# A change to a kernel

A Trainium2 kernel in Tile. Each change is traced through the code before it is run; then its result is given, and at the end why.

## The inputs

From the reference program:

~~~python
D_MODEL = 1024
BATCH = 1
SEQ = 256
DEPTH = 2
GRID_W = 64
CTX_LEN = 256
CHUNK = 128
A_GROUP_DIM = 128
A_GROUPS = D_MODEL // A_GROUP_DIM
D_A = A_GROUPS * A_GROUP_DIM
R_HEADS = 4
R_QK_DIM = D_MODEL // 8
R_V_DIM = D_MODEL // 4
D_RQK = R_HEADS * R_QK_DIM
D_RV = R_HEADS * R_V_DIM
D_IN = 2 * D_A + 2 * D_RQK + 2 * D_RV + 2 * D_MODEL
KV_START = 2 * D_A + D_RQK
KV_END = KV_START + D_RQK + D_RV
ROPE_BASE = 10000.0
MOE_GROUPS = 4
EXPERTS_PER_GROUP = 8
N_EXPERTS = MOE_GROUPS * EXPERTS_PER_GROUP
TOP_K = 2
EXPERT_FF = D_MODEL // 2
MOE_BLOCK = 128
EPS = 1e-6
kernel_name = 'hybrid_sgu_retention_hmoe_dit'
_drawn_inputs = setup_inputs
def setup_inputs(seed: int = 0) -> dict:
    key = jax.random.key(seed)
    ks = jax.random.split(key, 24)
    f32 = jnp.float32
    d = D_MODEL
    def nrm(k, shape, s):
        return jax.random.normal(k, shape, f32) * s
    base_logit = jnp.log(2.0 ** (5.0 + jnp.arange(R_HEADS, dtype=f32)) - 1.0)
    return {
        'x': nrm(ks[0], (BATCH, SEQ, d), 1.0),
        'c': nrm(ks[1], (BATCH, d), 1.0),
        'ctx': nrm(ks[2], (BATCH, CTX_LEN, d), 1.0),
        'c_ctx': nrm(ks[3], (d,), 1.0),
        'w_ada': nrm(ks[4], (DEPTH, d, 6 * d), 0.5 * d ** -0.5),
        'b_ada': nrm(ks[5], (DEPTH, 6 * d), 0.02),
        'g_mix': 1.0 + nrm(ks[6], (DEPTH, d), 0.02),
        'g_ffn': 1.0 + nrm(ks[7], (DEPTH, d), 0.02),
        'w_in': nrm(ks[8], (DEPTH, d, D_IN), d ** -0.5),
        'w_s': nrm(ks[9], (DEPTH, A_GROUPS, CHUNK, CHUNK), CHUNK ** -0.5),
        'b_s': 1.0 + nrm(ks[10], (DEPTH, A_GROUPS, CHUNK), 0.02),
        'g_sgu': 1.0 + nrm(ks[11], (DEPTH, D_A), 0.02),
        'decay_logit': base_logit + nrm(ks[12], (DEPTH, 2, R_HEADS), 0.1),
        'w_pa': nrm(ks[13], (DEPTH, D_A, d), D_A ** -0.5),
        'w_pb': nrm(ks[14], (DEPTH, D_RV, d), D_RV ** -0.5),
        'w_out': nrm(ks[15], (DEPTH, d, d), d ** -0.5),
        'w_group': nrm(ks[16], (DEPTH, d, MOE_GROUPS), d ** -0.5),
        'b_group': nrm(ks[17], (DEPTH, MOE_GROUPS), 0.01),
        'w_erouter': nrm(ks[18], (DEPTH, d, N_EXPERTS), d ** -0.5),
        'b_erouter': nrm(ks[19], (DEPTH, N_EXPERTS), 0.01),
        'w1': nrm(ks[20], (DEPTH, N_EXPERTS, d, EXPERT_FF), d ** -0.5),
        'w3': nrm(ks[21], (DEPTH, N_EXPERTS, d, EXPERT_FF), d ** -0.5),
        'w2': nrm(ks[22], (DEPTH, N_EXPERTS, EXPERT_FF, d), EXPERT_FF ** -0.5),
        'g_final': 1.0 + nrm(ks[23], (d,), 0.02),
    }
def setup_inputs(seed=0):
    import zlib
    import numpy as np
    out = dict(_drawn_inputs(seed))
    spreads = {}
    factors = {'g_mix': 4.774,
     'g_ffn': 3.173,
     'b_s': 5.356,
     'g_sgu': 8.0,
     'b_group': 8.0,
     'b_erouter': 6.847,
     'g_final': 2.905}
    for name, (base, spread) in spreads.items():
        noise = np.random.default_rng([zlib.crc32(name.encode()), seed]).standard_normal(out[name].shape)
        drawn = base * np.exp(spread * noise) if base else spread * noise
        out[name] = jnp.asarray(drawn.astype(out[name].dtype))
    for name, factor in factors.items():
        out[name] = (out[name] * factor).astype(out[name].dtype)
    return out
~~~

## The kernel

This version passes the check below. Parts that the changes do not touch are left out, as marked.

~~~python
import math
from contextlib import ExitStack
import numpy as np
import concourse.bass as bass
import concourse.tile as tile
from concourse import mybir
from concourse.masks import make_identity
from concourse._compat import with_exitstack
F32 = mybir.dt.float32
F32R = mybir.dt.float32r
BF16 = mybir.dt.bfloat16
I32 = mybir.dt.int32
# ... lines 13 to 17 left out
P = 128
D = 1024
KD = D // P
NX = 256
# ... lines 22 to 24 left out
DV = 256
# ... lines 26 to 29 left out
FF = 512
CAP = 64
NBLK = EXPERTS + 16
EPS = 1e-6
U0, VA0, Q0, K0, V0, GR0, GA0, GB0 = 0, 1024, 2048, 2560, 3072, 4096, 5120, 6144
# ... lines 35 to 41 stand in the diff
AHEAD = (4, 3)
@with_exitstack
def hybrid_kernel(
    ctx: ExitStack,
    tc: tile.TileContext,
    x_d, c_d, ctx_d, cctx_d, w_ada, b_ada, g_mix, g_ffn, w_in, w_s, b_s, g_sgu, decay,
    w_pa, w_pb, w_out, w_group, b_group, w_erouter, b_erouter, w1, w3, w2, g_final, rot_d, out_d,
    dump=None,
):
    nc = tc.nc
    depth = w_in.shape[0]
    V, S, G, T = nc.vector, nc.scalar, nc.gpsimd, nc.tensor
    const = ctx.enter_context(tc.tile_pool(name="const", bufs=1))
    u4 = ctx.enter_context(tc.tile_pool(name="u4", bufs=30))
    wp = ctx.enter_context(tc.tile_pool(name="wp", bufs=3))
    a4 = ctx.enter_context(tc.tile_pool(name="a4", bufs=7))
    t2 = ctx.enter_context(tc.tile_pool(name="t2", bufs=7))
    sm = ctx.enter_context(tc.tile_pool(name="sm", bufs=1))
    ps = ctx.enter_context(tc.tile_pool(name="ps", bufs=8, space=PSUM))
    dr = ctx.enter_context(tc.tile_pool(name="dr", bufs=1, space=DRAM))
    ctx.enter_context(tc.manual_schedule(engines={mybir.EngineType.PE, mybir.EngineType.SP}))
    cnt = [0]
    def nm(s):
        cnt[0] += 1
        return f"{s}_{cnt[0]}"
    def bank():
        return ps.tile([P, 512], F32, tag="mm", name=nm("mm"))
    def t2t(shape=(P, 512), dt=F32):
        return t2.tile(list(shape), dt, tag="t2", name=nm("t2"))
    def a4t(shape=(P, D), dt=F32):
        return a4.tile(list(shape), dt, tag="a4", name=nm("a4"))
    def u4t(shape=(P, D), dt=F32):
        return u4.tile(list(shape), dt, tag="u4", name=nm("u4"))
    def small(shape, dt=F32, tag=None, bufs=2):
        return sm.tile(list(shape), dt, tag=tag, name=nm(tag), bufs=bufs)
    def after(inst, gate):
        if gate is not None:
            tc.add_manual_dep(inst.ins, gate.ins.name,
                              mybir.DependencyInfo(mybir.DependencyClass.Sync, mybir.DependencyReason.DATA), reason="gate")
# ... lines 81 to 83 left out
    for t in range(4):
        xt = u4t()
        src = x_d[0, t * P:(t + 1) * P] if t < 2 else ctx_d[0, (t - 2) * P:(t - 1) * P]
# ... lines 87 to 97 left out
    G.iota(iota, pattern=[[1, P]], base=0, channel_multiplier=0, allow_small_or_imprecise_dtypes=True)
    after_p = t2t((P, P))
    G.iota(after_p, pattern=[[1, P]], base=0, channel_multiplier=-1, allow_small_or_imprecise_dtypes=True)
    upper = const.tile([P, P], BF16, name="upper")
    V.tensor_scalar(out=upper, in0=after_p, scalar1=0.0, scalar2=None, op0=ALU.is_gt)
# ... lines 103 to 109 left out
    ada_d = [dr.tile([2, 6 * D], F32, name=f"ada{l}") for l in range(depth)]
# ... lines 111 to 137 left out
        V.tensor_scalar(out=ax, in0=dec, scalar1=-1.0, scalar2=None, op0=ALU.mult)
        V.tensor_tensor(out=ax, in0=ax, in1=dec, op=ALU.min)
        S.activation(yy, ax, AF.Exp)
        V.tensor_scalar(out=ax, in0=yy, scalar1=2.0, scalar2=None, op0=ALU.add)
        V.reciprocal(ax, ax)
        V.tensor_tensor(out=yy, in0=yy, in1=ax, op=ALU.mult)
        V.tensor_tensor(out=ax, in0=yy, in1=yy, op=ALU.mult)
# ... lines 145 to 148 left out
        V.tensor_tensor(out=acc, in0=acc, in1=yy, op=ALU.mult)
        V.tensor_scalar(out=ax, in0=dec, scalar1=0.0, scalar2=None, op0=ALU.min)
        V.scalar_tensor_tensor(out=lgf, in0=acc, scalar=-2.0, in1=ax, op0=ALU.mult, op1=ALU.add)
        V.tensor_scalar(out=lgs[:, 0], in0=lg[:, :, 1], scalar1=-1.0, scalar2=None, op0=ALU.mult)
        V.tensor_scalar(out=lgs[:, 1], in0=lg[:, :, 0], scalar1=float(NX), scalar2=None, op0=ALU.mult)
        V.tensor_scalar(out=lgs[:, 2], in0=lg[:, :, 1], scalar1=float(NX), scalar2=None, op0=ALU.mult)
    def rsqrt(dst, src):
        n = src.shape[-1]
        G.tensor_tensor(out=dst, in0=src, in1=mhalf[:, 0:n], op=ALU.pow)
    def rms_of(ss):
        V.tensor_scalar(out=ss, in0=ss, scalar1=1.0 / D, scalar2=EPS, op0=ALU.mult, op1=ALU.add)
# ... lines 160 to 165 left out
        S.activation(junk, xt, AF.Square, accum_out=ss)
        return rms_of(ss)
    low_by = [V]
    def split_w(raw, shape=(P, 4, 256), view=None):
        hi = wp.tile(list(shape), F32R, tag="whi", name=nm("whi"))
        lo = wp.tile(list(shape), F32R, tag="wlo", name=nm("wlo"))
        rv = raw if view is None else view
        S.activation(hi, rv, AF.Copy)
        low_by[0].tensor_tensor(out=lo, in0=rv, in1=hi.bitcast(F32), op=ALU.subtract)
        return hi, lo
    between = ExitStack()
    background = []
    deferred = []
    ticks = [0]
    def tick():
        ticks[0] += 1
        while deferred and deferred[0][0] <= ticks[0]:
            deferred.pop(0)[1]()
        if background and ticks[0] % (2 if layer[0] else 8):
            background.pop(0)()
    def defer(n, fn):
        deferred.append((ticks[0] + n, fn))
        deferred.sort(key=lambda d: d[0])
    def flush():
        while deferred:
            deferred.pop(0)[1]()
    def keep_busy(n):
        o = bank()
        for _ in range(n):
            T.matmul(o[:, 0:P], lhsT=ident, rhs=iota, start=True, stop=True)
    later = []
    def piece(src, c0, kh):
# ... lines 198 to 203 stand in the diff
            nc.sync.dma_start(raw[:, :, i], w_in[l, kh * 512:(kh + 1) * 512, c0 + h * DK:c0 + (h + 1) * DK].rearrange("(k p) n -> p k n", p=P))
        hi, lo = split_w(raw, (P, 8, 2, 64), raw.rearrange("p k i (f e) -> p (k i) e f", e=2))
        return (hi.rearrange("p (k i) e f -> p k (i e f)", i=2), lo.rearrange("p (k i) e f -> p k (i e f)", i=2))
    def mm3(out, sh, sl, mh, ml, first, last):
        T.matmul(out, lhsT=sh, rhs=mh, start=first, stop=False)
        T.matmul(out, lhsT=sh, rhs=ml, start=False, stop=False)
        return T.matmul(out, lhsT=sl, rhs=mh, start=False, stop=last)
    coming, ready, taken, layer, units = [], [], [0], [0], []
    def pump(n):
        l = layer[0]
        for _ in range(n):
# ... lines 215 to 221 left out
            if 8 <= j < 8 + AHEAD[l] or (tag == "a4" and j < EXPERTS * 12 - 36):
                tl = a4t((P, 2, 512))
            elif tag and tag != "a4" and j < EXPERTS * 12 - 12:
                tl = wp.tile([P, 2, 512], F32, tag=tag, name=nm(tag))
            else:
                tl = u4t((P, 2, 512))
            if i < 8:
                src = (w1, w3)[i % 2][l, e].rearrange("(a p j) f -> p a j f", p=P, j=2)[:, i // 2]
            else:
                src = w2[l, e].rearrange("(s p) n -> p s n", p=P)[:, c]
                tl = tl.rearrange("p a b -> p (a b)")
            nc.sync.dma_start(tl, src)
            units.append(tl)
    def fill(n):
        while len(ready) < n and coming:
            ready.append(coming.pop(0)())
    def take():
        fill(3)
        taken[0] += 1
        pump(PRE[layer[0]][0].get(taken[0] - 1, 0))
        return ready.pop(0)
    def feat_major(jobs):
        os_ = [bank() for _ in jobs]
        for kh in range(2):
            wt = take()
            for o, (f, act, t0, t1) in zip(os_, jobs):
                for k in range(4):
                    ah, al = act[kh * 4 + k]
                    i = mm3(o[:, 0:t1 - t0], wt[0][:, k, f * P:(f + 1) * P], wt[1][:, k, f * P:(f + 1) * P],
# ... lines 251 to 265 stand in the diff
            i = tok_half(jobs, os_, kh)
            tick()
        return os_, i
    def split_act(dst_hi, dst_lo, src, eng=None):
        S.activation(dst_hi, src, AF.Copy)
        (eng or G).tensor_tensor(out=dst_lo, in0=src, in1=dst_hi.bitcast(F32), op=ALU.subtract)
    def ada_bias(l, v):
        b = t2t((P, 256))
        G.memset(b, 0.0)
        nc.sync.dma_start(b[0:P:32, :], b_ada[l, v * D:(v + 1) * D].rearrange("(j n) -> j n", j=4))
        return b
    raws, nexts = [], []
    def ada_raw(l, v, k, alloc=u4t):
        raw = alloc((P, 4, 256))
        nc.sync.dma_start(raw, w_ada[l, k * P:(k + 1) * P, v * D:(v + 1) * D].rearrange("p (j n) -> p j n", j=4))
        return raw
    HALF = D // 2
# ... lines 283 to 288 left out
    def ada_first(c):
        o = bank()
        units_ = []
        def load():
            k = len(units_)
            raw = u4t((P, 2, HALF))
            nc.sync.dma_start(raw, w_ada[0, k * P:(k + 1) * P, 0:2 * D].rearrange("p (v n) -> p v n", v=2)[:, :, c * HALF:(c + 1) * HALF])
            units_.append(raw)
# ... lines 297 to 302 left out
        def finish(b):
            r = t2t((P, 256))
            V.tensor_tensor(out=r, in0=o[:, 0:256], in1=b, op=ALU.add)
            o2 = bank()
            for c_ in range(2):
                T.transpose(o2[:, c_ * P:(c_ + 1) * P], r[:, c_ * P:(c_ + 1) * P], ident)
            for i in range(2):
                for v in range(2):
                    src = o2[:, 0:256].rearrange("p (b v j i) -> p b v j i", b=2, v=2, j=2)[:, :, v, :, i].rearrange("p b j -> p j b")
                    dst = mods[0][:, i, v, c * 4:c * 4 + 4].rearrange("p (j b) -> p j b", j=2)
                    if v == 0:
                        V.tensor_copy(dst, src)
                    else:
                        gc = gcol[:, 0, c * 4:c * 4 + 4].rearrange("p (j b) -> p j b", j=2)
                        V.scalar_tensor_tensor(out=dst, in0=src, scalar=1.0, in1=gc, op0=ALU.add, op1=ALU.mult)
        return load, step, finish
    def ada_steps(l, v):
        streams = 1 if l == depth - 1 and v > 1 else 2
# ... lines 321 to 327 stand in the diff
                    acc.append((u4t if ticks[0] < 24 else a4t)((P, 4, 256)))
                if k == 0 and i:
                    S.activation(acc[i], raw, AF.Copy, scale=cst[:, k, i:i + 1])
                elif k == 0:
                    V.tensor_scalar(out=acc[i], in0=raw, scalar1=cst[:, k, i:i + 1], scalar2=None, op0=ALU.mult)
                else:
                    V.scalar_tensor_tensor(out=acc[i], in0=raw, scalar=cst[:, k, i:i + 1], in1=acc[i], op0=ALU.mult, op1=ALU.add)
            if k == KD - 1:
                b = ada_bias(l, v)
                defer(2 if ticks[0] < 24 else 1, lambda: finish(b))
        def finish(b):
            o = bank()
# ... lines 340 to 347 left out
            if v < 2 or v == 3:
                defer(1, lambda: columns(r))
            if v == 4:
                g = t2t((P, 256))
                G.memset(g, 0.0)
                nc.sync.dma_start(g[0:P:32, :], g_ffn[l].rearrange("(j n) -> j n", j=4))
                V.scalar_tensor_tensor(out=rv, in0=rv, scalar=1.0, in1=g[:, None, :].to_broadcast([P, streams, 256]), op0=ALU.add, op1=ALU.mult)
            if v > 1:
                for i in range(streams):
                    G.dma_start(ada_d[l][i, v * D:(v + 1) * D].rearrange("(j n) -> j n", j=4), r[0:P:32, i])
        def columns(r):
            o2 = bank()
# ... lines 360 to 363 left out
            if v == 3 and l == 0:
                defer(1, lambda: router_const(l))
# ... lines 366 to 373 left out
    def ada_planned(vectors):
        for l, v in vectors:
            background.extend(ada_steps(l, v))
            nexts.extend((l, v, k) for k in range(KD))
    ada_planned([(0, v) for v in range(2, 6)] + [(1, v) for v in range(4)])
    rc = const.tile([P, 2, 36], F32, name="rc")
    def router_const(l):
        for i in range(1 if l == depth - 1 else 2):
            o = bank()
# ... lines 383 to 386 left out
    def load_small():
        nc.sync.dma_start(dec, decay.rearrange("l d h -> (l d h)").partition_broadcast(P))
    def load_router(l):
        nc.sync.dma_start(wr[:, :, 32:36], w_group[l].rearrange("(k p) n -> p k n", p=P))
        nc.sync.dma_start(wr[:, :, 0:32], w_erouter[l].rearrange("(k p) n -> p k n", p=P))
        for i in range(2):
            nc.sync.dma_start(rc[:, i, 32:36], b_group[l].partition_broadcast(P))
            nc.sync.dma_start(rc[:, i, 0:32], b_erouter[l].partition_broadcast(P))
    def row_everywhere(tl):
        for hh in range(2):
            o = bank()
            T.matmul(o, lhsT=ones32[0:1, 0:1].to_broadcast([1, P]), rhs=tl[0:1, hh * 512:(hh + 1) * 512], start=True, stop=True)
            S.activation(tl[:, hh * 512:(hh + 1) * 512], o, AF.Copy)
    def load_gating(l):
# ... lines 401 to 404 left out
        nc.sync.dma_start(bsb, b_s[l].rearrange("g p -> (g p)").partition_broadcast(P).rearrange("q (g p) -> q g p", g=8))
        def turn():
            for hh in range(2):
                o = bank()
                for g in range(4):
                    T.transpose(o[:, g * P:(g + 1) * P], wsr[:, hh * 4 + g], ident)
# ... lines 411 to 442 stand in the diff
        layer[0], taken[0] = l, 0
        units.clear()
        nt = 2 if last else 4
        nq = nt * P
        ns = nt // 2
        mod = mods[l]
        def normed(ts):
            r = []
            for t in ts:
# ... lines 452 to 454 left out
                r.append(xx)
            return r
        def turned_in(xx):
            xi = [u4t((P, 4, NX)) for _ in range(2)]
            for tt in range(2):
                for hh in range(2):
                    o = bank()
                    for k in range(4):
                        T.transpose(o[:, k * P:(k + 1) * P], xx[tt][:, (hh * 4 + k) * P:(hh * 4 + k + 1) * P], ident)
                    dst = xi[hh][:, :, tt * P:(tt + 1) * P]
                    if hh:
                        S.activation(dst, o.rearrange("p (k n) -> p k n", k=4), AF.Copy)
                    else:
                        V.tensor_copy(dst, o.rearrange("p (k n) -> p k n", k=4))
            return xi
        def modulated(i, xi, hi, lo_, k):
# ... lines 471 to 473 left out
            (G if k % 4 == 3 else V).tensor_tensor(out=lo_, in0=h, in1=hi.bitcast(F32), op=ALU.subtract)
# ... lines 475 to 477 left out
        def modulated_bank(i, o, tl, dst, kp, ways):
            for step in range(3):
                for k, w in ((2 * kp, ways[0]), (2 * kp + 1, ways[1])):
                    src, h, (hi, lo_) = o[:, (k % 2) * NX:(k % 2 + 1) * NX], tl[:, k % 4], dst[k]
# ... lines 482 to 490 left out
                    else:
                        (G if w[2] == "G" else V).tensor_tensor(out=lo_, in0=h, in1=hi.bitcast(F32), op=ALU.subtract)
        if not last:
# ... lines 494 to 504 left out
            hx = []
            for k in range(KD):
                hk = u4t((P, 2, NTOK), F32R)
                hx.append((hk[:, 0], hk[:, 1]))
            def mod_half(i, kh):
                for k in range(kh * 4, kh * 4 + 4):
                    modulated(i, xi[i], *(a[:, i * NX:(i + 1) * NX] for a in hx[k]), k)
            todo_ = list(range(KD))
            def next_step():
                if todo_:
                    k = todo_.pop(0)
# ... lines 516 to 522 left out
            low_by[0] = G
            fill(2)
            low_by[0] = V
            mod_half(1, 0)
            for k in range(KD):
                parts_[1][0]()
                if k == 3:
# ... lines 530 to 542 stand in the diff
            defer(2, gating[2])
            defer(6, load_small)
            defer(22, log_decay)
            defer(8, lambda: load_router(0))
        else:
            def pairs():
                r = []
                for k in range(KD):
                    if k % 2 == 0:
                        hk = u4t((P, 2, 2, NX), F32R)
                    r.append((hk[:, k % 2, 0], hk[:, k % 2, 1]))
                return r
            hx, hc, xc = pairs(), pairs(), []
            os_ = [bank() for _ in range(KD // 2)]
# ... lines 557 to 559 left out
            for kp in range(KD // 2):
                if kp % 2 == 0:
                    tl = u4t((P, 4, NX))
                modulated_bank(0, os_[kp], tl, hx, kp, ("SSV", "SSG") if kp % 2 else ("VVV", "VSV"))
            gating = load_gating(l)
            defer(6, gating[2])
            for i, f in enumerate(rest_of):
                defer(1 + i, f)
            defer(5, lambda: xc.extend(normed((2, 3))))
            def ctx_part(kp):
                if kp % 2 == 0:
                    xc.append(u4t((P, 4, NX)))
                o = bank()
                for tt in range(2):
                    turned_bank(xc, o, kp, tt)
                modulated_bank(1, o, xc[-1], hc, kp, ("SSG", "VSG"))
            for kp in range(KD // 2):
                defer(8 + kp, lambda kp=kp: ctx_part(kp))
            defer(13, between.close)
            defer(14, lambda: load_router(1))
            def ada_rest():
                ada_planned([(1, 4), (1, 5)])
                raws.append(ada_raw(*nexts.pop(0), a4t))
            defer(15, ada_rest)
# ... lines 584 to 590 stand in the diff
            return [lambda k: u[k // 2 * 2][:, k % 2], lambda k: u[k // 2 * 2 + 1][:, k % 2], lambda s: u[8 + s]]
# ... lines 592 to 612 stand in the diff
        vr = small([P, 4], tag="vrstd", bufs=1)
        V.tensor_scalar(out=vr[:, 0:nt], in0=mv[:, 0:nt, 1], scalar1=EPS, scalar2=None, op0=ALU.add)
        rsqrt(vr[:, 0:nt], vr[:, 0:nt])
        for t in range(nt):
            V.tensor_scalar(out=va[t], in0=va[t], scalar1=mv[:, t, 0:1], scalar2=vr[:, t:t + 1],
                            op0=ALU.subtract, op1=ALU.mult)
        def act_tiles():
            r = []
            per = NTOK // nq
            for k in range(KD):
                if k % per == 0:
                    tl = u4t((P, per, 2, nq), F32R)
                r.append((tl[:, k % per, 0], tl[:, k % per, 1]))
            return r
        yT = act_tiles()
        for pc in range(4):
            os_, _ = feat_major(fj)
            gus = []
            for gg in range(2):
                gu = t2t()
                S.activation(gu[:, 0:nq], os_[gg][:, 0:nq], AF.Gelu_apprx_tanh)
                gus.append(gu)
            def gate_u(pc=pc, gus=gus):
                for gg in range(2):
                    g = pc * 2 + gg
                    s = bank()
                    for t in range(nt):
                        T.matmul(s[:, t * P:(t + 1) * P], lhsT=va[t][:, g * P:(g + 1) * P], rhs=wsT[:, g], start=True, stop=True)
# ... lines 641 to 646 left out
                    split_act(yT[g][0], yT[g][1], y[:, 0:nq])
            defer(1, gate_u)
        mg = []
        for pc in range(4):
            if pc == 2:
                rd = u4t((P, 4, NX))
                nc.sync.dma_start(rd[:, 0:2], rot_d)
                G.iota(rd[:, 2:4], pattern=[[-P, 2], [1, NX]], base=0, channel_multiplier=-1, allow_small_or_imprecise_dtypes=True)
            os_, _ = feat_major(fj)
# ... lines 656 to 660 left out
            os_, _ = feat_major([(f, yT, 0, nq) for f in range(2)])
# ... lines 662 to 669 left out
        for h in range(HEADS):
# ... lines 671 to 679 left out
            os_, _ = feat_major(qkj)
            qk = []
            for i in range(2):
# ... lines 683 to 690 left out
                G.tensor_tensor(out=r[:, 0:NX], in0=tm[:, 0], in1=tm[:, 1], op=ALU.add)
                if n > NX:
                    S.activation(r[:, NX:n], os_[2][:, 0:NX] if last else o[:, NX:n], AF.Copy, scale=f)
                rp = u4t((P, 2, NTOK), F32R)
                split_act(rp[:, 0, 0:n], rp[:, 1, 0:n], r[:, 0:n])
                qk.append(rp)
            vh, vl, yb = u4t((P, 4, DV), F32R), u4t((P, 4, DV), F32R), u4t((P, 4, DV))
            gr = yb[:, 2:4] if last else u4t((P, 4, DV))
            scs = []
            def scores(qk=qk, scs=scs, dself=dself, dcross=dcross):
                for s in range(ns):
                    keys = ((0, dself), (2, dcross)) if s == 0 else ((2, dself),)
                    for j, (k0, dm) in enumerate(keys):
                        o = bank()
                        for kt in range(2):
                            kh, kl = (qk[1][:, part, (k0 + kt) * P:(k0 + kt + 1) * P] for part in range(2))
                            qh, ql = (qk[0][:, part, s * NX:(s + 1) * NX] for part in range(2))
                            mm3(o[:, kt * NX:(kt + 1) * NX], kh, kl, qh, ql, True, True)
                        sc = t2t((P, 2, NX))
                        V.tensor_tensor(out=sc, in0=o.rearrange("p (k n) -> p k n", k=2), in1=dm, op=ALU.mult)
                        scp = u4t((P, 2, 2, NX), F32R)
                        split_act(scp[:, 0], scp[:, 1], sc, V)
                        scs.append(scp)
            def values(scs=scs, yb=yb, vh=vh, vl=vl, gr=gr):
# ... lines 715 to 717 left out
                for s in range(ns):
                    kts = range(4) if s == 0 else range(2)
                    o = bank()
                    for tt in range(2):
                        for kt in kts:
                            sh, sl = (scs[2 * s + kt // 2][:, part, kt % 2, tt * P:(tt + 1) * P] for part in range(2))
                            vk = kt if s == 0 else 2 + kt
                            mm3(o[:, tt * DV:(tt + 1) * DV], sh, sl, vh[:, vk], vl[:, vk], kt == 0, kt == kts[-1])
                    for tt in range(2):
                        V.bn_stats(st[:, 2 * s + tt], o[:, tt * DV:(tt + 1) * DV])
                        V.bn_aggr(mv[:, 2 * s + tt], st[:, 2 * s + tt])
                    V.tensor_scalar(out=rs[:, 2 * s:2 * s + 2], in0=mv[:, 2 * s:2 * s + 2, 1], scalar1=EPS, scalar2=None, op0=ALU.add)
                    rsqrt(rs[:, 2 * s:2 * s + 2], rs[:, 2 * s:2 * s + 2])
                    for tt in range(2):
# ... lines 732 to 737 stand in the diff
                    for t in range(nt):
# ... lines 739 to 753 stand in the diff
            if pc == 0:
                gate_a = gate_a_
            for f in range(2):
                if len(sgb) * nq % 1024 == 0:
                    sgt = u4t((P, 1024 // nq, nq))
                s = sgt[:, len(sgb) % (1024 // nq)]
                S.activation(s, os_[f][:, 0:nq], AF.Sigmoid)
                sgb.append(s)
        mT = []
        for _ in range(ns):
            tls = [u4t((P, 2, 2, NX), F32R) for _ in range(KD // 2)]
            mT.append([(tls[k // 2][:, k % 2, 0], tls[k // 2][:, k % 2, 1]) for k in range(KD)])
# ... lines 766 to 768 left out
        for pc in range(4):
            os_, gate_b = feat_major([(f, yT, 0, nq) for f in range(2)])
            m = [t2t() for _ in range(2)]
# ... lines 772 to 775 left out
            for f in range(2):
                for i in range(ns):
                    split_act(*mT[i][pc * 2 + f], m[f][:, i * NX:(i + 1) * NX], V)
        X = mybir.AxisListType.X
        res = []
        for t in range(nt):
            if l == 0:
                rt = u4t()
                after(nc.sync.dma_start(rt, x_d[0, t * P:(t + 1) * P] if t < 2 else ctx_d[0, (t - 2) * P:(t - 1) * P]), gate_a)
            else:
                rt = xs[t]
            res.append(rt)
        split = nt == 4
        h2 = [u4t() for _ in range(nt)]
        h2h, h2l = {}, {}
        V.memset(lo[:, :, 36:40], LOW)
# ... lines 792 to 794 left out
        ef = small([P, 4, 2], tag="ef", bufs=1)
        wgt = small([P, 4, 2], tag="wgt", bufs=1)
        ssq = small([P, 4, 4], tag="ssq", bufs=1)
        def residual(pc, ts, os_, ms):
            cs = slice(pc * 256, (pc + 1) * 256)
# ... lines 800 to 810 stand in the diff
                for f in range(2):
                    T.transpose(o[:, (2 * j + f) * P:(2 * j + f + 1) * P], h2[t][:, pc * 256 + f * P:pc * 256 + (f + 1) * P], ident)
            r = t2t()
            n = 2 * len(ts) * P
            S.activation(r[:, 0:n], o[:, 0:n], AF.Copy)
            return r
        def logits(pc, ts, r, o):
            for j, t in enumerate(ts):
# ... lines 819 to 821 left out
        def route_piece(pc):
            rs_ = [turned(pc, (2 * i, 2 * i + 1)) for i in range(ns)]
            def rest():
                o = bank()
                for i in range(ns):
                    logits(pc, (2 * i, 2 * i + 1), rs_[i], o)
                ov, lv = o[:, 0:nt * 36], lr[:, 0:nt].rearrange("p t e -> p (t e)")
                if pc == 0:
                    V.tensor_copy(lv, ov)
# ... lines 831 to 841 stand in the diff
            tl = u4t()
            nc.sync.dma_start(tl, ada_d[l][i, 3 * D:4 * D].partition_broadcast(P))
            sh2.append(tl)
        pump(PRE[l][1])
        def out_tile(t, amid=None):
            o = bank()
            for k in range(KD):
                if amid and k in amid:
                    amid[k]()
                ah, al = (a[:, t % 2 * P:(t % 2 + 1) * P] for a in mT[t // 2][k])
                i = mm3(o[:, 0:256], ah, al,
                        wts[k // 4][0][:, k % 4], wts[k // 4][1][:, k % 4], k == 0, k == KD - 1)
            residual(3, [t], [o[:, 0:256]], ms[l, 3])
# ... lines 855 to 859 left out
        def scaled(t):
            S.activation(h2[t], h2[t], AF.Copy, scale=rs4[:, t:t + 1])
            G.tensor_tensor(out=h2[t], in0=h2[t], in1=sh2[t // 2], op=ALU.add)
        def first_part(t):
            h2h[t] = u4t((P, D), F32R)
            S.activation(h2h[t], h2[t], AF.Copy)
        def second_part(t, eng):
            h2l[t] = u4t((P, D), F32R)
# ... lines 868 to 871 left out
        lob = bank()
        tr = {}
        flush()
        def last_turned(t):
            tr[t] = turned(3, (t,))
            final(t)
        def last_logits(t):
            logits(3, (t,), tr[t], lob)
# ... lines 880 to 885 stand in the diff
            elif op[0] == "o":
                gate_c = out_tile(t)
            elif op[0] == "O":
                gate_c = out_tile(t, {2: lambda: last_logits(1), 5: lambda: last_turned(2)})
            elif op[0] == "t":
# ... lines 891 to 895 left out
        if last:
# ... lines 897 to 900 left out
        if split:
            for t in range(nt):
                first_part(t)
            second_part(0, G)
        lrv, lobv = lr[:, 0:nt], lob[:, 0:nt * 36].rearrange("p (t e) -> p t e", e=36)
        V.tensor_tensor(out=lobv, in0=lobv, in1=lrv, op=ALU.add)
        V.tensor_tensor(out=lobv, in0=lobv, in1=rs4[:, 0:nt, None].to_broadcast([P, nt, 36]), op=ALU.mult)
        V.tensor_tensor(out=lo[:, 0:nt, 0:36].rearrange("p (s t) e -> p s t e", t=2), in0=lobv.rearrange("p (s t) e -> p s t e", t=2),
# ... lines 909 to 913 left out
        for t in range(nt):
            V.max(gm[:, t], lo[:, t, 32:40])
        for t in range(nt):
            V.max_index(gi[:, t], gm[:, t], lo[:, t, 32:40])
# ... lines 918 to 920 left out
        V.tensor_tensor(out=goh, in0=iota[:, None, 0:GROUPS].to_broadcast([P, nt, GROUPS]),
                        in1=gf.to_broadcast([P, nt, GROUPS]), op=ALU.is_equal)
        V.tensor_scalar(out=goh, in0=goh, scalar1=-LOW, scalar2=LOW, op0=ALU.mult, op1=ALU.add)
        ein = lr[:, :, 0:EXPERTS]
        V.tensor_tensor(out=ein[:, 0:nt].rearrange("p t (g e) -> p t g e", g=GROUPS),
                        in0=lo[:, 0:nt, 0:32].rearrange("p t (g e) -> p t g e", g=GROUPS),
# ... lines 927 to 935 left out
        for j, dst in ((1, ohp), (0, oh[:, 0:nt, 0])):
            V.tensor_tensor(out=dst, in0=iota[:, None, 0:EXPERTS].to_broadcast([P, nt, EXPERTS]),
                            in1=efp[:, :, j:j + 1].to_broadcast([P, nt, EXPERTS]), op=ALU.is_equal)
        V.tensor_tensor(out=ohs[:, 0:nt], in0=ohp, in1=oh[:, 0:nt, 0], op=ALU.add)
# ... lines 940 to 950 left out
        V.scalar_tensor_tensor(out=far, in0=pp[:, 0:nt * EXPERTS].rearrange("p (t e) -> p t e", e=EXPERTS), scalar=1.0, in1=ohs[:, 0:nt],
                               op0=ALU.add, op1=ALU.mult)
# ... lines 953 to 968 left out
        V.tensor_scalar(out=negm[:, 0:nt], in0=gm[:, 0:nt, 0:1], scalar1=-1.0, scalar2=None, op0=ALU.mult)
# ... lines 970 to 972 left out
        V.tensor_tensor(out=dex[:, 0:nt], in0=em[:, 0:nt, 1:2], in1=em[:, 0:nt, 0:1], op=ALU.subtract)
# ... lines 974 to 1082 left out
        def weighted(o, e2, sw, ys):
            for n in range(2):
                src, w = o[n], sw[n * 64:(n + 1) * 64, e2:e2 + 1]
# ... lines 1086 to 1180 left out
        held = []
# ... lines 1182 to 1184 left out
        for e in range(EXPERTS):
# ... lines 1186 to 1235 left out
            if e == 1:
                for i in range(ns):
                    tl = u4t()
# ... lines 1239 to 1271 left out
        os_ = {(t, hh): collected(*todo, P, t, hh) for hh in range(2) for t in range(2)}
        y10 = t2t()
        S.activation(y10, os_[1, 0], AF.Copy)
        G.tensor_tensor(out=y10, in0=y10, in1=g2[0][:, 0:512], op=ALU.mult)
        G.tensor_tensor(out=res[1][:, 0:512], in0=res[1][:, 0:512], in1=y10, op=ALU.add)
# ... lines 1277 to 1281 left out
        with tc.If(nov > 0):
            with tc.For_i(0, nov, 1):
# ... lines 1284 to 1311 left out
                for wd, m in ((w1, KD), (w3, KD), (w2, 4)):
                    src = wd[l, bass.ds(ev, 1)]
                    q = m // 4
                    src = src.rearrange("o (a p j) n -> p (o a) j n", p=P, j=q)
                    tls = []
                    for i in range(4):
                        tl = u4t((P, q, 1024 // q))
# ... lines 1319 to 1370 left out
def kernel(**inputs):
# ... lines 1372 to 1375 left out
    for name in _INS + ['rotary']:
        a = _rotary_table() if name == 'rotary' else np.ascontiguousarray(inputs[name])
        arrays[f"in_{name}_dram"] = a
        args.append(nc.dram_tensor(f"in_{name}_dram", a.shape, mybir.dt.from_np(a.dtype), kind="ExternalInput").ap())
    args.append(nc.dram_tensor("out_0_dram", (1, NX, D), F32, kind="ExternalOutput").ap())
# ... lines 1381 to 1384 left out
~~~

## The check

Each version is built for the chip and then run in the instruction-level simulator with its race detector on. The run must end, and the outputs must be finite and agree with the reference within bounds. A version can fail by a data race, a semaphore race, a deadlock, NaN or inf, wrong values, a read of memory that it has not written, or a refusal by the build. The simulator fills memory that was never written with NaN and refuses most reads of bytes that still belong to an earlier tile. Tile gives a tile its slot at its first write; tiles of one tag take their slots in the order in which the code first writes them, while other ready work may be reordered; a deadlock over slots is found when the kernel is built.

## Change 1, to the kernel above

~~~diff
--- before.py
+++ after.py
@@ -35,7 +35,7 @@
 LOW = -3.0e38
 PRE = (({29: 1, 52: 1, 55: 1, 57: 1, 60: 1, 62: 2, 64: 1, 68: 2, 76: 1}, 5, 9),
        ({4: 1, 8: 2, 12: 1, 18: 1, 33: 1, 38: 1, 47: 1, 50: 2, 58: 1, 59: 1, 60: 1, 61: 1, 63: 1, 65: 1, 73: 1, 74: 1, 75: 1}, 2, 12))
-HEAD = 3
+VA_FIRST = [(0, 0), (0, 1), (1, 0), (1, 1), (1, 2), (1, 3), (0, 2), (0, 3)]
 RING = (25, 35)
 KEPT = [dict(zip((*range(a, a + 5), *range(b, b + 4)), ("raw", "raw", "raw") + 3 * ("whi", "wlo"))) for a, b in ((12, 19), (24, 29))]
 KEPT[1].update({8: "a4", 9: "a4", 10: "a4"})
@@ -198,6 +198,15 @@
         raw = wp.tile([P, 4, 256], F32, tag="raw", name=nm("raw"))
         nc.sync.dma_start(raw, src[kh * 512:(kh + 1) * 512, c0:c0 + 256].rearrange("(k p) n -> p k n", p=P))
         return (lambda: split_w(raw)) if later else split_w(raw)
+    def piece_wide(src, c0, q):
+        raw = wp.tile([P, 2, 512], F32, tag="raw", name=nm("raw"))
+        nc.sync.dma_start(raw, src[q * 256:(q + 1) * 256, c0:c0 + 512].rearrange("(k p) n -> p k n", p=P))
+        return (lambda: split_w(raw, (P, 2, 512))) if later else split_w(raw, (P, 2, 512))
+    def piece_vg(l, h, q):
+        raw = wp.tile([P, 2, 2, DV], F32, tag="raw", name=nm("raw"))
+        for i, c0 in enumerate((V0, GR0)):
+            nc.sync.dma_start(raw[:, :, i], w_in[l, q * 256:(q + 1) * 256, c0 + h * DV:c0 + (h + 1) * DV].rearrange("(k p) n -> p k n", p=P))
+        return split_w(raw.rearrange("p k i n -> p k (i n)"), (P, 2, 512))
     def piece_qk(l, h, kh):
         raw = wp.tile([P, 4, 2, P], F32, tag="raw", name=nm("raw"))
         for i, c0 in enumerate((Q0, K0)):
@@ -251,15 +260,28 @@
                             ah[:, t0:t1], al[:, t0:t1], kh == 0 and k == 0, kh == 1 and k == 3)
             tick()
         return os_, i
-    def tok_half(jobs, os_, kh, alone=False, between=None):
+    def tok_half(jobs, os_, kh):
         wt = take()
         for o, (act, t0) in zip(os_, jobs):
             for k in range(4):
                 ah, al = act[kh * 4 + k]
-                i = mm3(o, ah[:, t0:t0 + P], al[:, t0:t0 + P], wt[0][:, k], wt[1][:, k], (kh == 0 or alone) and k == 0, (kh == 1 or alone) and k == 3)
+                i = mm3(o, ah[:, t0:t0 + P], al[:, t0:t0 + P], wt[0][:, k], wt[1][:, k], kh == 0 and k == 0, kh == 1 and k == 3)
+        return i
+    def tok_quarter(jobs, os_, q, first, last, between=None):
+        wt = take()
+        for o, (act, t0, n) in zip(os_, jobs):
+            for k in range(2):
+                ah, al = act[q * 2 + k]
+                i = mm3(o[:, 0:n], ah[:, t0:t0 + P], al[:, t0:t0 + P], wt[0][:, k, 0:n], wt[1][:, k, 0:n], first and k == 0, last and k == 1)
             if between:
                 between()
         return i
+    def tok_wide(jobs):
+        os_ = [bank() for _ in jobs]
+        for q in range(4):
+            i = tok_quarter(jobs, os_, q, q == 0, q == 3)
+            tick()
+        return os_, i
     def tok_major(jobs):
         os_ = [bank()[:, 0:256] for _ in jobs]
         for kh in range(2):
@@ -321,7 +343,7 @@
         acc = []
         def step(k):
             raw = raws.pop(0)
-            if nexts:
+            for _ in range(min(len(nexts), (2 if not layer[0] and ticks[0] > 24 else 1) - len(raws))):
                 raws.append(ada_raw(*nexts.pop(0), u4t if ticks[0] < 30 else a4t))
             for i in range(streams):
                 if k == 0:
@@ -411,32 +433,36 @@
                 V.tensor_copy(wsT[:, hh * 4:hh * 4 + 4], o.rearrange("p (g q) -> p g q", g=4))
         return wsT, bsb, turn
     ms = {}
-    def mod_slices(l, pc):
+    def mod_slices(l, pc, gate=None):
         r = []
         for i in range(1 if l == depth - 1 else 2):
             tl = t2t((P, 2, 256))
-            nc.sync.dma_start(tl, ada_d[l][i].rearrange("(v n) -> v n", v=6)[2:5:2, pc * 256:(pc + 1) * 256].partition_broadcast(P))
+            after(nc.sync.dma_start(tl, ada_d[l][i].rearrange("(v n) -> v n", v=6)[2:5:2, pc * 256:(pc + 1) * 256].partition_broadcast(P)), gate)
             r.append(tl)
         return r
     def out_piece(l, pc, kh):
         r = piece(w_out[l], pc * 256, kh)
-        if kh:
+        if kh and pc == 3:
             ms[l, pc] = mod_slices(l, pc)
         return r
+    def out_wide(l, q):
+        r = piece_wide(w_out[l], 0, q)
+        if q > 1:
+            ms[l, q - 2] = mod_slices(l, q - 2)
+        return r
     def plan(l):
-        va_order = [(pc, kh) for pc in range(4) for kh in range(2)]
-        if l == 0:
-            va_order.sort(key=lambda a: (a[0] >= HEAD, a[1] if a[0] < HEAD else a[0], a[0] if a[0] < HEAD else a[1]))
-        for kh, src, cols in ([(kh, w_in, VA0 + pc * 256) for pc, kh in va_order]
-                              + [(kh, w_in, U0 + pc * 256) for pc in range(4) for kh in range(2)]
+        for g, q in (VA_FIRST if l == 0 else [(g, q) for g in range(2) for q in range(4)]):
+            coming.append(lambda g=g, q=q: piece_wide(w_in[l], VA0 + g * 512, q))
+        for kh, src, cols in ([(kh, w_in, U0 + pc * 256) for pc in range(4) for kh in range(2)]
                               + [(kh, w, c0 + pc * 256) for pc in range(4) for w, c0 in ((w_in, GA0), (w_pa, 0)) for kh in range(2)]):
             coming.append(lambda kh=kh, src=src, cols=cols: piece(src[l], cols, kh))
         for h in range(HEADS):
             coming.extend([lambda kh=kh, h=h: piece_qk(l, h, kh) for kh in range(2)])
-            coming.extend([lambda kh=kh, c=c: piece(w_in[l], c, kh) for c in (V0 + h * DV, GR0 + h * DV) for kh in range(2)])
+            coming.extend([lambda q=q, h=h: piece_vg(l, h, q) for q in range(4)])
         coming.extend([lambda kh=kh, c=c: piece(w_in[l], GB0 + c * 256, kh) for c in range(4) for kh in range(2)])
         coming.extend([lambda kh=kh, c=c: piece(w_pb[l], c * 256, kh) for c in range(4) for kh in range(2)])
-        coming.extend([lambda kh=kh, c=c: out_piece(l, c, kh) for c in range(4) for kh in range(2)])
+        coming.extend([lambda q=q: out_wide(l, q) for q in range(4)])
+        coming.extend([lambda kh=kh, c=c: out_piece(l, c, kh) for c in range(2, 4) for kh in range(2)])
     plan(0)
     for l in range(depth):
         last = l == depth - 1
@@ -530,13 +556,17 @@
                     fill(3)
                     ada_first_bias(1)
             first = []
-            for pc in range(HEAD):
-                b2 = [bank() for _ in range(nt // 2)]
-                tok_half([(hx, t * P) for t in range(nt)], [b2[t // 2][:, t % 2 * 256:(t % 2 + 1) * 256] for t in range(nt)], 0, True, next_step)
-                part = u4t((P, 4, 256))
-                for t2_ in range(2):
-                    S.activation(part[:, 2 * t2_:2 * t2_ + 2], b2[t2_].rearrange("p (t n) -> p t n", t=2), AF.Copy)
-                first.append(part)
+            wide = [(hx, t * P, 512) for t in range(nt)]
+            for g in range(2):
+                vo = [bank() for _ in range(nt)]
+                for q in range(2):
+                    tok_quarter(wide, vo, q, q == 0, q == 1 and g == 0, next_step)
+                if g == 0:
+                    for t in range(nt):
+                        if t % 2 == 0:
+                            part = u4t((P, 2, 512))
+                        S.activation(part[:, t % 2], vo[t], AF.Copy)
+                        first.append(part[:, t % 2])
             start.close()
             raws.append(ada_raw(*nexts.pop(0)))
             gating = load_gating(0)
@@ -584,7 +614,8 @@
             defer(20, lambda: router_const(1))
         fj = [(f, hx, 0, nq) for f in range(2)]
         tj = [(hx, t * P) for t in range(nt)]
-        kvj = tj + [(hc, t * P) for t in range(2)] if last else tj
+        tw = [(hx, t * P, 512) for t in range(nt)]
+        vgj = tw + [(hc, t * P, DV) for t in range(2)] if last else tw
         qkj = fj + [(1, hc, 0, NX)] if last else fj
         def expert_weights(e):
             u = units[12 * e:12 * e + 12]
@@ -592,21 +623,23 @@
         wsT, bsb = gating[0:2]
         va = [u4t() for _ in range(nt)]
         lo = small([P, 4, 40], tag="lo", bufs=1)
-        stats = lo.rearrange("p a b -> p (a b)")[:, 0:96].rearrange("p (t c s) -> p t c s", t=4, c=4)
-        for pc in range(4):
-            if not last and pc < HEAD:
-                os_ = [bank()[:, 0:256] for _ in tj]
-                tok_half(tj, os_, 1, True)
-                tick()
-                for t in range(nt):
-                    V.tensor_tensor(out=first[pc][:, t], in0=os_[t], in1=first[pc][:, t], op=ALU.add)
-                os_ = [first[pc][:, t] for t in range(nt)]
+        stats = lo.rearrange("p a b -> p (a b)")[:, 0:48].rearrange("p (t c s) -> p t c s", t=4, c=2)
+        for g in range(2) if last else (1, 0):
+            if last:
+                os_, _ = tok_wide(tw)
             else:
-                os_, _ = tok_major(tj)
+                os_ = vo if g else [bank() for _ in tw]
+                for q in (2, 3):
+                    tok_quarter(tw, os_, q, q == 2 and not g, q == 3)
+                    tick()
+                if not g:
+                    for t in range(nt):
+                        V.tensor_tensor(out=first[t], in0=os_[t], in1=first[t], op=ALU.add)
+                    os_ = first
             for t in range(nt):
-                dst = va[t][:, pc * 256:(pc + 1) * 256]
+                dst = va[t][:, g * 512:(g + 1) * 512]
                 S.activation(dst, os_[t], AF.Gelu_apprx_tanh)
-                V.bn_stats(stats[:, t, pc], dst)
+                V.bn_stats(stats[:, t, g], dst)
         mv = small([P, 4, 2], tag="vmv", bufs=1)
         for t in range(nt):
             V.bn_aggr(mv[:, t], stats[:, t].rearrange("p a b -> p (a b)"))
@@ -732,6 +765,7 @@
                         t = 2 * s + tt
                         V.tensor_scalar(out=yb[:, t], in0=o[:, tt * DV:(tt + 1) * DV], scalar1=mv[:, t, 0:1], scalar2=rs[:, t:t + 1],
                                         op0=ALU.subtract, op1=ALU.mult)
+                        G.tensor_tensor(out=yb[:, t], in0=yb[:, t], in1=gr[:, t], op=ALU.mult)
             def back(h=h, yb=yb):
                 for f in range(2):
                     o = bank()
@@ -739,15 +773,13 @@
                         T.transpose(o[:, t * P:(t + 1) * P], yb[:, t, f * P:(f + 1) * P], ident)
                     split_act(yT[2 * h + f][0], yT[2 * h + f][1], o[:, 0:nq], V)
             defer(1 if h or last else 2, scores)
-            os_, _ = tok_major(kvj)
+            os_, _ = tok_wide(vgj)
             for t in range(4):
-                split_act(vh[:, t], vl[:, t], os_[t], V)
+                split_act(vh[:, t], vl[:, t], os_[t][:, 0:DV], V)
+            for t in range(nt):
+                S.activation(gr[:, t], os_[t][:, DV:2 * DV], AF.Silu)
             defer(1, values)
-            os_, _ = tok_major(tj)
-            for t in range(nt):
-                S.activation(gr[:, t], os_[t], AF.Silu)
-                G.tensor_tensor(out=yb[:, t], in0=yb[:, t], in1=gr[:, t], op=ALU.mult)
-            defer(2, back)
+            defer(3, back)
         sgb = []
         for pc in range(4):
             os_, gate_a_ = feat_major(fj)
@@ -800,11 +832,12 @@
             for t, o in zip(ts, os_):
                 V.tensor_tensor(out=o, in0=o, in1=ms[t // 2][:, 0], op=ALU.mult)
             for t, o in zip(ts, os_):
-                V.tensor_tensor(out=res[t][:, cs], in0=res[t][:, cs], in1=o, op=ALU.add)
+                done = V.tensor_tensor(out=res[t][:, cs], in0=res[t][:, cs], in1=o, op=ALU.add)
             for t, o in zip(ts, os_):
                 (G if pc < 3 else V).tensor_tensor(out=h2[t][:, cs], in0=res[t][:, cs], in1=ms[t // 2][:, 1], op=ALU.mult)
             for t, o in zip(ts, os_):
                 S.activation(o, res[t][:, cs], AF.Square, accum_out=ssq[:, t, pc:pc + 1])
+            return done
         def turned(pc, ts):
             o = bank()
             for j, t in enumerate(ts):
@@ -831,11 +864,17 @@
                 else:
                     V.tensor_tensor(out=lv, in0=lv, in1=ov, op=ALU.add)
             return rest
-        for pc in range(3):
-            os_, _ = tok_major([(mT[t // 2], t % 2 * P) for t in range(nt)])
-            residual(pc, range(nt), os_, ms[l, pc])
-            if pc < 2:
-                defer(1, lambda pc=pc: defer(1, route_piece(pc)))
+        os_, _ = tok_wide([(mT[t // 2], t % 2 * P, 512) for t in range(nt)])
+        for pc in range(2):
+            done = residual(pc, range(nt), [o[:, pc * 256:(pc + 1) * 256] for o in os_], ms[l, pc])
+            if pc == 0:
+                ms[l, 2] = mod_slices(l, 2, done)
+        waiting = []
+        defer(1, lambda: waiting.append(route_piece(0)))
+        defer(2, lambda: waiting.pop(0)())
+        defer(3, lambda: waiting.append(route_piece(1)))
+        os_, _ = tok_major([(mT[t // 2], t % 2 * P) for t in range(nt)])
+        residual(2, range(nt), os_, ms[l, 2])
         wts = [take() for _ in range(2)]
         sh2 = []
         for i in range(ns):
@@ -880,6 +919,7 @@
         for op in ("o0 r o1 R t0 o2 l0 t1 s0 O3 l2 t3 s1 l3" if nt == 4 else "o0 r t0 o1 R l0 t1 l1").split():
             t = int(op[1]) if op[1:] else None
             if op == "r":
+                waiting.pop(0)()
                 rest = route_piece(2)
             elif op == "R":
                 rest()
~~~

### Trace

1. Hunks in order.
 - `HEAD` goes and `VA_FIRST` comes.
 - `piece_wide` and `piece_vg` are new (tag "raw", 4 KiB per partition).
 - `tok_half` loses `alone` and `between`; `tok_quarter` and `tok_wide` are new and use full 2 KiB banks.
 - `step` of the ada stream may prefetch two raws.
 - `mod_slices` takes a gate; `out_wide` is new; `plan` is reordered.
 - The layer-0 head holds four banks `vo` open and keeps `first` in two u4 tiles.
 - `vgj` replaces `kvj`; `stats` shrinks from 96 to 48 columns.
 - The `yb` times `gr` product moves into `values`; `back` moves to defer 3.
 - `residual` returns `done`; the output loop uses wide banks and `waiting`.

2. Does the weight order match its consumers? Layer 0 `plan` gives (g,q) = (0,0),(0,1),(1,0),(1,1),(1,2),(1,3),(0,2),(0,3). The head loop takes g=0 q=0,1, then g=1 q=0,1. The later loop `(1, 0)` takes q=2,3 for g=1, then q=2,3 for g=0. All eight agree. For the last layer, `tok_wide` runs g=0 and then g=1, q=0..3, and so does the plan.

3. Is the number of `take` calls kept, since `PRE` is keyed on `taken`? The va part had 8 pieces and still has 8. A head had 2 qk + 2 v + 2 gr = 6 and now has 2+4. The output had 8 and now has 4 wide + 4 (c=2,3; kh=0,1). Takes: four in `tok_wide`, two in `tok_major`, two in `wts`, which is 8. The counts hold and `wts[k // 4]` still receives the pc=3 halves.

4. Shapes of the split weights. `piece_wide` makes raw [P,2,512], with rows q*256..+256 as (k p), so k indexes chunk 2q+k. `tok_quarter` uses `act[q * 2 + k]`, which matches. `piece_vg` fills raw[:, :, i] with [P,2,256] and merges (i n) to 512, contiguous, so V sits in columns 0..255 and GR in 256..511. The readers `os_[t][:, 0:DV]` and `os_[t][:, DV:2 * DV]` agree. `whi` and `wlo` tiles remain 1024 fp32 each. `later` is an empty list at the point shown, so `piece_vg` returning the split directly matches `piece_qk`. `piece_wide` keeps the `later` form, as `piece` did.

5. Accumulation flags. For g=0 in the head, q=0 k=0 starts and q=1 k=1 stops. For g=1, q=0 starts, q=1 has `last` false, and later `q == 2 and not g` is false while q=3 closes. The bits of those four banks must stay set across the gap. The Trainium skill says `first_mm` clears only its own bank and quadrants, and live tiles never share a bank, so the partial sums survive. For g=0 in the second loop, q=2 starts in fresh banks and `first` is added. Each matmul in `tok_wide` writes n=512, exactly one bank. For `vgj`, hc jobs have n=256 with `wt[0][:, k, 0:256]`, the V columns only, and vh t=2,3 read 0:DV only.

6. Bank slots: eight with tag "mm". In the head, g=0 holds four, then g=1 takes four more while g=0's copies run. `between` is `next_step`, whose body is partly left out; it calls steps of the modulation and perhaps `ada_first` work. At g=1, does anything request a bank with all eight taken? g=0's banks are released by the four `S.activation(part...)` copies, which depend only on g=0's matmuls, so the next request waits for a finished reader rather than for itself. `vo` for g=1 stays live through `start.close()`, `turn` and the first q=2,3 ticks, leaving four banks. Deferred functions at those ticks (`gating[2]` at 2) take one or two banks each and read them out themselves.

7. Then g=0 in the second loop requests four banks while g=1's four await the Gelu and bn_stats; the Gelu frees them. With `ada_first` accumulators closed by the end of the head (`next_step`, body partly unseen), the pressure is within eight. In `vgj` for layer 1, six banks are live, and `scores` through defer 1 fires at the first tick, needing o banks. There ns=1, so it requests one bank; qkj's three banks were read earlier into r. 6+1 fits. For layer 0, four are live plus three sequential score banks.

8. Does a deferred function inside `tok_wide` need something only issued after? `scores` is deferred 1 (or 2) before the wide pass and fires inside it; `values` is deferred after `vh` and `gr` are written. It fires one tick on, in the next head's qk pass, reading `gr` already written by the Silu. For the last head it fires in the GB0 pass. The old code multiplied `yb` by `gr` after `values`; now the product follows the write of `yb[:, t]` inside `values`, for t in 2s..2s+1. For layer 1, ns=1 gives t=0,1, while `gr = yb[:, 2:4]` occupies 2,3, so there is no overlap.

9. `back` at defer 3: the next head's ticks are qk kh=0 (values), kh=1, then wide q=0 (back), at which `scores` of h+1 also fires. `back` writes `yT[2h+f]`, the same tiles. For the last head it fires at tick 3 of the GB0 passes, four passes of two ticks, before w_pb reads `yT`. The earlier readers of the old `yT` (w_pa) are long done.

10. Is the G operand legal? `G.tensor_tensor(out=yb, in0=yb, in1=gr)` is all u4, SBUF. The `first` add writes SBUF from one PSUM input and one SBUF input on V. `residual` receives `o[:, 0:256]` and `o[:, 256:512]` of one bank, V in place and S with its output on PSUM in fp32; same-bank access by two engines is serialized by Tile. `turned(pc)` reads `h2`, SBUF.

11. `ms` tiles. Old: each `out_piece` with kh=1 loads mod slices. New: q=2 loads ms 0, q=3 ms 1, ms 2 follows after pc=0's residual with gate `done`, and ms 3 comes with out_piece(3,1). t2 has seven slots of 2 KiB. Layer 0: ms0 and ms1 are four tiles; `fill(3)` fetches q=2 and q=3 two takes early, in the last w_pb passes, where `m` tiles use two t2 slots each: 4+2=6 of 7, plus left-out t2 users. Releasing `m` depends on split_act, not on ms.

12. Can the ms2 allocation block SP for ever? The ms2 DMAs (two tiles) are issued on SP, which is scheduled manually, after pc=0's residual is traced. Before them SP already holds fills from the takes of `tok_wide`: with q=3 taken, `ready` holds out_piece(2,0) and (2,1), with no ms for pc=2 since `kh and pc == 3`. Slots: ms0 (2), ms1 (2), ms2 (2) is six. ms0 is not needed by anything after `done` except h2's product on G, which frees it. `residual(1)` uses ms1, not ms2, and is traced after `residual(0)`, so it cannot wait on ms2. The gate is `done` on V, which depends on the PSUM of `tok_wide`, already on PE ahead.

13. Is ms3 fetched at a legal point? It is the last item of `coming`, fetched by `fill(3)` during the `tok_major` takes for pc=2. The first take fills out_piece(3,0), the second (3,1), so ms3 is first written after ms2. ms3 needs two slots: ms2 two, ms1 two releasing after residual(1), then route_piece's `r` tiles (two per call). Tile order: ms0, ms1, ms2, then r of route_piece(0), traced at the first tick of `tok_major`. The take with ms3 is the second, so r(0) comes before ms3 and its logits `rest` at tick 2, after ms3. r(0)'s logits sit on PE after ms3's trace. Up to ms3 the seven slots cycle ms0, ms1 (released by residual 0/1 on V and G), ms2 (2), r(0) (2), ms3 (2) = six held. That fits seven without needing `rest`.

14. Afterwards: defer 3 has not fired by the end of `tok_major` (two ticks), so `route_piece(1)` waits for `flush()`, traced before the out_tile sequence: r(1) takes two, with ms2 released after residual(2) and r(0) after its logits. ms3 (2) + r(1) (2) = 4. Op "r" then runs `waiting.pop(0)()`, which is rest(1), before `route_piece(2)`; `waiting` holds exactly one item, since the defer 2 pop removed piece 0. `rest()` with pc=0 copies `lr` first, and pieces 1 and 2 add, so the order is right.
 - In "o0 r ..." `out_tile` uses ms3 and a bank; r(1) holds until "r". t2: ms3 2, r(1) 2, r(2) 2, tr one: 7, with r(1) released by rest(1) traced before.

15. `stats`: 4·2·6=48 columns of a 160-column tile; bn_stats over 512 columns, two equal groups, gives 12 values into bn_aggr. `lo[:, :, 36:40]` is memset later, after stats are consumed.

16. Ada prefetch: `min(len(nexts), 2 - len(raws))` after the pop. With len(raws) 0 it fetches two, with 1 one, and the range is never harmful if negative. In layer 1 the value is `1 - len(raws)`: with none left after the pop it gives one, and the next pop finds one. The final pops find raws because nexts and steps are equal in number. `ada_rest` appends one raw after exhaustion. a4 has seven slots: acc two, raws two more, beside gate units under `AHEAD`; with `j` units up to four: 2+2+4=8 if all overlap. Units are pumped first at taken 29 in layer 0, and j from 8 needs many pumps (8 units by taken 68), whereas the 64 background steps run at seven of eight ticks from the start. They finish near tick 75, around when taken 76 brings the ninth or later unit.

17. That overlap in step 16: pumps total 1+1+1+1+1+2+1+2+1=11 by taken 76, so j=8,9,10 fall at takes 68 to 76: at most three a4 tiles before the `PRE[l][1]` pump. 2+2+3=7 fits the seven, and the raws have run out by about then. Layer 0 has 8+8+16+24+8+8+8=80 takes, so steps end inside. Left-out acc and a4 users cannot be checked.

18. u4 space: `first` falls from three [P,4,256] tiles to two [P,2,512], so 30 slots are eased, and `gr` for one head lives a little longer (its product is now in `values`). `back` for head h fires in the first wide tick of head h+1, traced before that head's vh writes, so slots ask for nothing that comes after.

19. Weighing. Weight order, flags, bank counts and column layouts all close. The riskiest new access is the ms2 load gated on `done` over the seven t2 slots, closed because ms0 and ms1 are read out by the traced residuals without needing SP. What stays open is slot pressure in a4 and PSUM behind left-out lines, a deadlock if anything. The forecast is a pass.

Verdict before the run: it passes the check (chance of passing: 73 in 100).

### Result

The version passed the check. It also gave the right result on a Trainium2 chip.

## Why change 1 passed

A near version deadlocked:

~~~text
DeadlockException: Deadlock detected!
Tile t2_745_4395 (needed by I-4396, InstTensorTensor from kernel.py::368) is waiting for a slot of tag 't2' of pool 't2' (bufs=7); all of that tag's slots are held by t2_719_4210, t2_720_4212, t2_733_4305, t2_737_4314, t2_738_4316, t2_741_4381, t2_743_4388.
[cut]
~~~

From that version to this one:

~~~diff
--- before.py
+++ after.py
@@ -872,5 +872,6 @@
         waiting = []
         defer(1, lambda: waiting.append(route_piece(0)))
-        defer(2, lambda: (waiting.pop(0)(), waiting.append(route_piece(1))))
+        defer(2, lambda: waiting.pop(0)())
+        defer(3, lambda: waiting.append(route_piece(1)))
         os_, _ = tok_major([(mT[t // 2], t % 2 * P) for t in range(nt)])
         residual(2, range(nt), os_, ms[l, 2])
~~~

The tightest place that the runs show is the t2 tag, seven slots, in layer 0's `tok_major` for pc=2.

The code decides the demand. By its second tick, ms2 holds two slots until `residual(2)`, and ms3 holds two until the output tiles. An ada bias holds one: the 64th background step falls on tick 73, the first of this pass, and `defer(2 if ticks[0] < 24 else 1, lambda: finish(b))` puts its finish on tick 74.

The near version also ran `route_piece(1)` on that tick, ahead of the finish. Its two `r` tiles made seven, and their reader, `rest`, is traced only at op "r". The creation order matches the message: t2_719/720 are ms2, t2_733 the bias, t2_737/738 ms3, t2_741/743 the `r` tiles. t2_745 is first written at line 368, which the diff's line numbers place in the left-out part of the ada `finish`; it found no slot. Why `residual(2)`, traced later, could not free ms2 first is not shown.

`defer(3, lambda: waiting.append(route_piece(1)))` prevents this. `tok_major` ticks only twice, so the piece waits for `flush()`, traced after `residual(2)`. At tick 74 five slots remain needed once `rest(0)` reads piece 0, so the finish has room. Op "r" then pops exactly one waiting piece.

The pass and the right chip result cover the version as a whole.

The trace in hindsight. The forecast was right. Step 14 decided it: `route_piece(1)` comes at `flush()`, after `residual(2)`.

Step 13, "= six held", is false: the ada bias makes seven with ms2, ms3 and r(0); it fits only because `rest(0)` frees r(0) before the finish's tile.

Step 14's "t2: ms3 2, r(1) 2, r(2) 2, tr one: 7" counts too many: `rest(1)` and `rest(2)` are both traced before `t0`, so those four need not be held with `tr`. Its "ms3 (2) + r(1) (2) = 4" counts too few: the finish's tile, passed on by `defer(1, lambda: columns(r))`, makes five at the flush, still within seven.

Step 16's "near tick 75" is two ticks late: 73 − 9 = 64 steps gives tick 73, at the 77th take (key 76 of `PRE`), inside the critical pass.

Step 7's "six banks are live" is false: with nt = 2, `vgj` has two `tw` jobs and two `hc` jobs, so four. Its "it requests one bank" is false too: for s = 0 `scores` has two keys and takes two banks in turn. The slots still suffice.

Step 11's "in the last w_pb passes" is false: `fill(3)` fetches a piece two takes ahead, so q=2 and q=3 come in at the first two takes of `tok_wide`.

Steps 6, 7, 11 and 17 leaned on left-out lines; the pass settles their slot doubts for this build.

To carry over. When deferred work that holds pool slots is moved between ticks, count every other deferred user of that tag at the same tick, background work included, and find where each held tile's last reader is traced.
